# A change to a kernel

A Trainium2 kernel in raw Bass. Each change is traced through the code before it is run; then its result is given, and at the end why.

## The inputs

From the reference program:

~~~python
D_MODEL = 2048
BATCH = 1
SEQ = 128
DEPTH = 1
DEC_BATCH = 1
DEC_SEQ = 128
PAST_LEN = 128
GRID_W = 64
NA_HEADS = 8
HEAD_DIM = 128
NA_WIDTH = NA_HEADS * HEAD_DIM
FOURIER_GROUPS = 4
FOURIER_GROUP_DIM = 256
FOURIER_WIDTH = FOURIER_GROUPS * FOURIER_GROUP_DIM
WIN_ROWS_MAX = 8
WIN_COLS = 16
N_GROUPS = 4
EXPERTS_PER_GROUP = 4
N_EXPERTS = N_GROUPS * EXPERTS_PER_GROUP
TOP_K_FINE = 2
EXPERT_HIDDEN = 512
N_MOD = 6
IN_WIDTH = FOURIER_WIDTH + 3 * NA_WIDTH + 2 * D_MODEL
Q_BLOCK = 128
EPS = 1e-6
NEG_INF = -1e30
kernel_name = "hybrid_fnet_natten_hmoe_diffusion_step"
_drawn_inputs = setup_inputs
def setup_inputs(seed: int = 0) -> dict:
    key = jax.random.key(seed)
    ks = jax.random.split(key, 24)
    f32 = jnp.float32
    def nrm(k, shape, scale):
        return jax.random.normal(k, shape, f32) * scale
    cache_shape = (DEC_BATCH, DEPTH, PAST_LEN, NA_HEADS, HEAD_DIM)
    return {
        "x_prompt": nrm(ks[0], (BATCH, SEQ, D_MODEL), 1.0),
        "x_sample": nrm(ks[1], (DEC_BATCH, DEC_SEQ, D_MODEL), 1.0),
        "cache_k_ctx": nrm(ks[2], cache_shape, 1.0),
        "cache_v_ctx": nrm(ks[3], cache_shape, 1.0),
        "c": nrm(ks[4], (DEC_BATCH, D_MODEL), 1.0),
        "c_ctx": nrm(ks[5], (D_MODEL,), 1.0),
        "norm1_g": 1.0 + nrm(ks[6], (DEPTH, D_MODEL), 0.02),
        "norm2_g": 1.0 + nrm(ks[7], (DEPTH, D_MODEL), 0.02),
        "w_ada": nrm(ks[8], (DEPTH, D_MODEL, N_MOD * D_MODEL), 0.5 * D_MODEL ** -0.5),
        "b_ada": nrm(ks[9], (DEPTH, N_MOD * D_MODEL), 0.01),
        "w_in": nrm(ks[10], (DEPTH, D_MODEL, IN_WIDTH), D_MODEL ** -0.5),
        "b_in": nrm(ks[11], (DEPTH, IN_WIDTH), 0.01),
        "w_fourier": nrm(ks[12], (DEPTH, FOURIER_WIDTH, D_MODEL), FOURIER_WIDTH ** -0.5),
        "w_na_o": nrm(ks[13], (DEPTH, NA_WIDTH, D_MODEL), NA_WIDTH ** -0.5),
        "rpb": nrm(ks[14], (DEPTH, NA_HEADS, 2 * WIN_ROWS_MAX - 1, 2 * WIN_COLS - 1), 0.02),
        "w_out": nrm(ks[15], (DEPTH, D_MODEL, D_MODEL), D_MODEL ** -0.5),
        "w_router_group": nrm(ks[16], (DEPTH, D_MODEL, N_GROUPS), D_MODEL ** -0.5),
        "b_router_group": nrm(ks[17], (DEPTH, N_GROUPS), 0.01),
        "w_router_expert": nrm(ks[18], (DEPTH, D_MODEL, N_EXPERTS), D_MODEL ** -0.5),
        "b_router_expert": nrm(ks[19], (DEPTH, N_EXPERTS), 0.01),
        "w_exp_gate": nrm(ks[20], (DEPTH, N_EXPERTS, D_MODEL, EXPERT_HIDDEN), D_MODEL ** -0.5),
        "w_exp_up": nrm(ks[21], (DEPTH, N_EXPERTS, D_MODEL, EXPERT_HIDDEN), D_MODEL ** -0.5),
        "w_exp_down": nrm(ks[22], (DEPTH, N_EXPERTS, EXPERT_HIDDEN, D_MODEL), EXPERT_HIDDEN ** -0.5),
        "final_norm_g": 1.0 + nrm(ks[23], (D_MODEL,), 0.02),
    }
def setup_inputs(seed=0):
    import zlib
    import numpy as np
    out = dict(_drawn_inputs(seed))
    spreads = {}
    factors = {'cache_k_ctx': 2.994,
     'norm1_g': 2.919,
     'norm2_g': 6.919,
     'b_ada': 4.295,
     'b_in': 6.191,
     'rpb': 8.0,
     'b_router_group': 8.0,
     'b_router_expert': 8.0,
     'final_norm_g': 2.877}
    for name, (base, spread) in spreads.items():
        noise = np.random.default_rng([zlib.crc32(name.encode()), seed]).standard_normal(out[name].shape)
        drawn = base * np.exp(spread * noise) if base else spread * noise
        out[name] = __import__('jax').numpy.asarray(drawn.astype(out[name].dtype))
    for name, factor in factors.items():
        out[name] = (out[name] * factor).astype(out[name].dtype)
    return out
~~~

## The kernel

This version passes the check below. Parts that the changes do not touch are left out, as marked.

~~~python
from contextlib import ExitStack
import numpy as np
import concourse.bass as bass
from concourse import mybir
ALU = mybir.AluOpType
ACT = mybir.ActivationFunctionType
F32 = mybir.dt.float32
F32R = mybir.dt.float32r
X = mybir.AxisListType.X
P = 128
TOK = 128
NS = 2
D = 2048
KD = D // P
COL = 512
HEADS, HD = 8, 128
NA = HEADS * HD
FW, FG, FGD = 1024, 4, 256
KF = FW // P
GRID_W, ROWS, WIN = 64, 2, 16
# ... lines 21 to 24 left out
LOAD_K, UNIT_K = 4, 2
RAW, AHEAD = 4, 4
ARAW = 4
MRAW = 11
SCRATCH = 4096
CHUNK_UNITS = KD // UNIT_K
# ... lines 31 to 51 left out
def shape_constants():
# ... lines 53 to 62 left out
    col = np.arange(GRID_W)
    start = np.clip(col - WIN // 2, 0, GRID_W - WIN)
    ok = (col[None, :] >= start[:, None]) & (col[None, :] < start[:, None] + WIN)
# ... lines 66 to 93 left out
def backbone_step(nc, x_prompt, x_sample, cache_k, cache_v, c, c_ctx, norm1_g, norm2_g, w_ada, b_ada,
                  w_in, b_in, w_fourier, w_na_o, rpb, w_out, w_rg, b_rg, w_re, b_re, w_gate, w_up,
                  w_down, final_g, constants, routing, y_prompt, y_sample, new_k, new_v):
    ada_v = w_ada.rearrange("l (p k) n -> p (l k) n", k=KD)
# ... lines 98 to 112 left out
    shift_rows = nc.dram_tensor("shift_rows", [NS, D], F32, kind="Internal").ap()
    gate_rows = nc.dram_tensor("gate_rows", [NS, D], F32, kind="Internal").ap()
    norm_rows = nc.dram_tensor("norm_rows", [NS, D], F32, kind="Internal").ap()
    with ExitStack() as ctx:
# ... lines 117 to 133 left out
        w_hi = own("w_hi", [P, AHEAD, UNIT_K, COL], F32R)
        w_lo = own("w_lo", [P, AHEAD, UNIT_K, COL], F32R)
        raw = own("raw", [P, RAW, LOAD_K, COL])
        mraw = place("mraw", [P, 2 * RAW, LOAD_K * COL], M)
        A, F, B = region(32 * KB), region(32 * KB), region(16 * KB)
        x0 = place("x0", [P, NS, D], A)
        araw = place("araw", [P, ARAW, LOAD_K, COL], F)
# ... lines 141 to 143 left out
        t_hi = place("t_hi", [P, NS, D], H, F32R)
        t_lo = place("t_lo", [P, NS, D], H + 16 * KB, F32R)
# ... lines 146 to 149 left out
        x1 = place("x1", [P, NS, D], F)
        ga2b = place("ga2b", [P, NS, D], F + 16 * KB)
# ... lines 152 to 160 left out
        squares = place("squares", [P, D], B)
# ... lines 162 to 172 left out
        fa = [place(f"fa{half}", [P, FG * NS, TOK], A + (4 + 16 * half) * KB) for half in range(2)]
# ... lines 174 to 191 left out
        mraw_g = place("mraw_g", [P, LOAD_K * COL], G)
# ... lines 193 to 204 left out
        mraw_x = own("mraw_x", [P, LOAD_K * COL])
        mraw_y = own("mraw_y", [P, LOAD_K * COL])
        mraw_a = place("mraw_a", [P, 2, LOAD_K * COL], A + 16 * KB)
        mraw_f = place("mraw_f", [P, 2, LOAD_K * COL], F + 16 * KB)
        cpad = own("cpad", [P, KD, 32])
# ... lines 210 to 232 left out
        bank = [ctx.enter_context(nc.psum_tensor(f"bank{i}", [P, COL], F32)) for i in range(8)]
        ada_done = sem("ada_done")
        raw_landed = [sem(f"raw_landed{i}") for i in range(RAW)]
        raw_done = [sem(f"raw_done{i}") for i in range(RAW)]
# ... lines 237 to 277 left out
        comb_step, exp_arg, exp_ready = sem("comb_step"), sem("exp_arg"), sem("exp_ready")
        silu_ready, hid_ready = sem("silu_ready"), sem("hid_ready")
        routing_in, chosen_ready, rank_done, rounds_ready = (
            sem("routing_in"), sem("chosen_ready"), sem("rank_done"), sem("rounds_ready"))
        pick_ready, pickT_done, pickT_ready, slot_w_done, slot_w_ready = (
            sem("pick_ready"), sem("pickT_done"), sem("pickT_ready"), sem("slot_w_done"), sem("slot_w_ready"))
        gather_done, xg_ready, hT_done, hidT_ready = (
            sem("gather_done"), sem("xg_ready"), sem("hT_done"), sem("hidT_ready"))
        key_moved, tail_step = sem("key_moved"), sem("tail_step")
        ga2_ready, y_scaled, x2_ready, yv_ready = sem("ga2_ready"), sem("y_scaled"), sem("x2_ready"), sem("yv_ready")
        down_done, dhi_ready, d_ready = sem("down_done"), sem("dhi_ready"), sem("d_ready")
        scatter_done, y_added = sem("scatter_done"), sem("y_added")
        gfin_done, ga2_done, y_ready, out_sent, kv_sent = (
            sem("gfin_done"), sem("ga2_done"), sem("y_ready"), sem("out_sent"), sem("kv_sent"))
        y_ready_act, x2_squared = sem("y_ready_act"), sem("x2_squared")
        dve_step, act_step = sem("dve_step"), sem("act_step")
        P0_CHUNKS, BLOCKS = 6, 4
        L_LOOP = P0_CHUNKS * (BLOCKS - 1)
        L_MAIN = 4 * P0_CHUNKS
        L_MERGE = L_MAIN + 4 * (8 - P0_CHUNKS)
        L_OUT = L_MERGE + 4 * 12
        L_ALL = L_OUT + 4 * 4
        A_SUPER = 32
        L_LAST_ADA = L_LOOP + 96 - A_SUPER
        LATE_ADA = 4
        PROJ_COLS = [FW, FW + NA, FW + 2 * NA, FW + COL, FW + NA + COL, FW + 2 * NA + COL, 0, COL]
        SHIFT1, SCALE1, GATE1, SHIFT2, SCALE2, GATE2 = range(6)
        ring_order = ["dense"] * (L_LOOP + 1)
        for l in range(L_LOOP, L_ALL):
            ring_order += ["ada"] * (l < L_LAST_ADA - LATE_ADA) + ["dense"] * (l + 1 < L_ALL)
        ring_order += ["ada"] * LATE_ADA
# ... lines 309 to 316 stand in the diff
        ADA_LEAD = 1
        def super_end(super_chunk):
            return L_LOOP + 16 * (super_chunk - GATE1) + 15 - ADA_LEAD
        def supers_at(l):
            pair = range(l - L_LOOP, l - L_LOOP + 2) if (l - L_LOOP) % 2 == 0 else ()
            return [A_SUPER + i for i in pair if i < L_LAST_ADA - LATE_ADA - L_LOOP]
        def chunk_of(l):
            if l < L_MAIN:
                return l % P0_CHUNKS, l // P0_CHUNKS, 4
            if l < L_MERGE:
                return P0_CHUNKS + (l - L_MAIN) // 4, (l - L_MAIN) % 4, 4
            if l < L_OUT:
                i, w = (l - L_MERGE) // 12, (l - L_MERGE) % 12
                if w < 8:
                    return 8 + 4 * i + w // 4, w % 4, 4
                return 10 + 4 * i + (w - 8) // 2, w % 2, 2
            return 24 + (l - L_OUT) // 4, (l - L_OUT) % 4, 4
        def banks_of(chunk):
            pair = (chunk + 1) % 2
            return 2 * pair, 2 * pair + 1
# ... lines 337 to 344 left out
        SP_DENSE = L_OUT + RAW
# ... lines 346 to 355 left out
        ONCE, ONCE_AT = 4, 2 * RAW
# ... lines 357 to 359 left out
            return n if n < ONCE_AT else n - ONCE
        def load_at(place):
            return place if place < ONCE_AT else place + ONCE
        def slab(n):
            if single_use(n):
                return (mraw_a[:, 0], mraw_a[:, 1], mraw_f[:, 0], mraw_f[:, 1])[n - ONCE_AT]
            slot = place_in_ring(n) % MRAW
            return mraw[:, slot] if slot < 2 * RAW else (mraw_g, mraw_x, mraw_y)[slot - 2 * RAW]
        def landed(n):
            return part_landed[ARAW + n - ONCE_AT] if single_use(n) else mraw_landed[place_in_ring(n) % MRAW]
        def landed_value(r, n):
            if single_use(n):
                return r * 48 + 16
            slot, turn = place_in_ring(n) % MRAW, place_in_ring(n) // MRAW
            return r * 16 * len(range(slot, LOADS - ONCE - LAST_PIECES, MRAW)) + 16 * turn + 16
        def piece_value(r, n):
            return ADA_PARTS + r * 32 + 32 if n < ARAW else r * 48 + 48
        def used_value(r, n):
            return r * LOADS + n + 1
        def round_count(engine):
# ... lines 380 to 393 stand in the diff
            if l < L_MERGE:
                view, col = in_v, PROJ_COLS[chunk]
            elif l < L_OUT:
                i, kind = (chunk - 8) // 4, (chunk - 8) % 4
                view = (in_v, in_v, na_v, fo_v)[kind]
                col = i * COL + (FW + 3 * NA, FW + 3 * NA + D, 0, 0)[kind]
# ... lines 400 to 407 stand in the diff
            for s in range(NS):
                sp.dma_start(x0[:, s], x_v[s]).then_inc(x_in, 16)
            def ada_block_load(b, j):
                n = 8 * b + j
                if n >= ARAW:
                    sp.wait_ge(ada_done, n - ARAW + 1)
                for m in (SHIFT1, SCALE1):
                    sp.dma_start(araw[:, n % ARAW, 2 * m:2 * m + 2],
                                 ada_v[:, 2 * j:2 * j + 2, m * D + b * COL:m * D + (b + 1) * COL]).then_inc(part_landed[n % ARAW], 16)
            for j in range(8):
                ada_block_load(0, j)
            dense_load(sp, 0)
            for b in range(1, BLOCKS):
                for i in range(P0_CHUNKS):
                    if i < 4:
                        ada_block_load(b, 2 * i)
                        ada_block_load(b, 2 * i + 1)
                    dense_load(sp, P0_CHUNKS * (b - 1) + i + 1)
            for l in range(L_LOOP, SP_DENSE - 1):
                if l < L_LAST_ADA - LATE_ADA:
                    ada_super_load(sp, A_SUPER + l - L_LOOP)
                dense_load(sp, l + 1)
            def expert_load(n, view, row, col):
                sp.dma_start(slab(n).rearrange("p (a m) -> p a m", a=1),
                             view[:, row:row + 1, col:col + D]).then_inc(landed(n), 16)
            def slot_free(r, n):
                place = place_in_ring(n)
                if place >= MRAW:
                    sp.wait_ge(loads_used, used_value(r, load_at(place - MRAW)))
                else:
                    last = range(place, LOADS - ONCE, MRAW)[-1]
                    sp.wait_ge(loads_used, used_value(r - 1, load_at(last)))
                sp.sem_inc(slots_freed, 1)
            def gate_up_loads(r, i, q, up):
                for x in range(PAIR):
                    n = 2 * gate_up_unit(i, q, up) + x
                    slot_free(r, n)
                    expert_load(n, (gate_v, up_v)[up], i * PAIR + x, q * LOAD_K * COL)
            def down_loads(r, i):
                for k in range(KE):
                    for x in range(PAIR):
                        n = 2 * down_unit(i, k) + x
                        slot_free(r, n)
                        expert_load(n, down_v, (i * PAIR + x) * KE + k, 0)
            def last_down_loads(r):
                for q in range(D // COL):
                    for half in range(2):
                        n = 2 * down_unit(PAIRS - 1, q) + half
                        slot_free(r, n)
                        for x in range(PAIR):
                            row = ((PAIRS - 1) * PAIR + x) * KE + 2 * half
                            sp.dma_start(slab(n)[:, 2 * x * COL:(2 * x + 2) * COL].rearrange("p (k m) -> p k m", k=2),
                                         down_v[:, row:row + 2, q * COL:(q + 1) * COL]).then_inc(part_landed[2 * q + half], 16)
            rounds_end = sp.alloc_register("rounds_end")
            sp.reg_mov(rounds_end, 1)
            with sp.Fori(0, rounds_end) as r:
                def first_gate_up_load(n):
                    expert_load(n, (gate_v, up_v)[n // 2 % 2], n % 2, n // 4 * LOAD_K * COL)
                first_gate_up_load(13)
# ... lines 467 to 472 stand in the diff
                    sp.wait_ge(unit_used, 2 * L_ALL - 2 + n % 2 * 2)
                    first_gate_up_load(n)
                first_gate_up_load(9)
# ... lines 476 to 483 stand in the diff
                slot_free(r, 15)
                first_gate_up_load(15)
                for i in range(1, PAIRS):
                    for q in range(2):
                        for up in range(2):
                            gate_up_loads(r, i, q, up)
                    down_loads(r, i - 1)
                    for q in (2, 3):
                        for up in range(2):
                            gate_up_loads(r, i, q, up)
                last_down_loads(r)
                sp.wait_ge(x2_squared, r * 8 + 8)
                sp.sem_inc(slots_freed, 1)
                for place in range(MRAW):
                    slot_free(r + 1, load_at(place))
            sp.wait_ge(y_ready_act, 1)
            sp.dma_start(y_v[0][:, 0:2 * COL], x1[:, 0, 0:2 * COL]).then_inc(out_sent, 16)
            for s in range(NS):
                sp.wait_ge(y_ready, s + 1)
                sp.dma_start(y_v[s][:, 2 * COL:4 * COL], x1[:, s, 2 * COL:4 * COL]).then_inc(out_sent, 16)
            sp.wait_ge(out_sent, 16 * NS * 2)
            sp.wait_ge(kv_sent, 32)
        @block.gpsimd
        def _(pool):
            nc.gpsimd.memset(rpbpad[:], 0.0).then_inc(pads_zero, 1)
            nc.gpsimd.memset(cpad[:], 0.0).then_inc(pads_zero, 1)
# ... lines 510 to 531 left out
            def load_bin(n):
# ... lines 533 to 535 left out
                col = PROJ_COLS[n] if n < 8 else FW + 3 * NA + n % 2 * D + (n - 8) // 2 * COL
                if n >= 2:
                    pool.wait_ge(chunk_read, read)
                pool.dma_start(bin_[:, n % 2], b_in[0, col:col + COL].partition_broadcast(P)).then_inc(bin_landed[n % 2], 16)
# ... lines 540 to 544 left out
            def gate1_bias_row():
# ... lines 546 to 548 left out
                for row in range(NS):
                    pool.dma_start(gbrow[row:P:32], b_ada[0, 2 * D:3 * D].rearrange("(j c) -> j c", j=4)).then_inc(bias_row_in, 16)
# ... lines 551 to 605 left out
            pool.dma_start(shp[:, NS:NS + 1], b_ada[0:1, 3 * D:4 * D].rearrange("a (p k) -> p a k", k=KD)).then_inc(shift_in, 16)
# ... lines 607 to 612 left out
            for row in (NS, 16 + NS):
                pool.dma_start(garow[row:P:32, 1], b_ada[0, 5 * D:6 * D].rearrange("(j c) -> j c", j=4)).then_inc(bias2_row_in, 16)
            for row in (GFIN_ROW, 16 + GFIN_ROW):
                pool.dma_start(garow[row:P:32, 1], final_g.rearrange("(j c) -> j c", j=4)).then_inc(bias2_row_in, 16)
            for row in range(NS):
                for n, src in enumerate((b_ada[0, 4 * D:5 * D], norm2_g[0])):
# ... lines 619 to 626 left out
            pool.wait_ge(unit_used, 2 * L_OUT)
            for s in range(NS):
                pool.dma_start(x1[:, s], x_v[s]).then_inc(x1_in, 16)
            for n in range(D // COL):
                fetch_gate_rows(n)
                fetch_norm_rows(n)
            pool.wait_ge(routing_in, 16)
            pool.wait_ge(rpb_staged, 16 * HEADS + 16)
        @block.tensor
        def _(pe):
            def ada_block(b, j):
                n = 8 * b + j
                if j == 0 and b == 1:
                    pe.wait_ge(vecT_ready, 1)
                if j == 0 and b >= 2:
                    pe.wait_ge(mod_ready, b - 1)
                pe.wait_ge(part_landed[n % ARAW], ada_landed_count(n))
                for g in range(4):
                    last = nc.tensor.matmul(bank[7 - b % 2][32 * g:32 * g + 32], cpad[:, 2 * j + g % 2], araw[:, n % ARAW, g],
                                            start=j == 0, stop=j == 7)
                last.then_inc(ada_done, 1)
            def ada_super(a):
                n = ADA_AT[a]
                super_chunk, k = GATE1 + (a - A_SUPER) // KD, (a - A_SUPER) % KD
                if k == 0:
                    if super_chunk == GATE1:
# ... lines 653 to 663 stand in the diff
                n, u = DENSE_AT[l], 2 * l + half
# ... lines 665 to 671 stand in the diff
                    for s in range(NS):
                        o = bank[banks_of(chunk)[s]][:]
                        nc.tensor.matmul(o, hi[:, k, s], wh, start=k == first, stop=False)
                        nc.tensor.matmul(o, hi[:, k, s], wl, start=False, stop=False)
                        last = nc.tensor.matmul(o, lo[:, k, s], wh, start=False, stop=k == final)
                last.then_inc(unit_used, 1)
# ... lines 678 to 684 stand in the diff
                        for t in range(UNIT_K):
                            k, u = LOAD_K * quad + UNIT_K * half + t, 2 * l + half
                            wh, wl = w_hi[:, u % AHEAD, t], w_lo[:, u % AHEAD, t]
                            nc.tensor.matmul(o, m_hi[:, k, s], wh, start=False, stop=False)
                            nc.tensor.matmul(o, m_hi[:, k, s], wl, start=False, stop=False)
                            last = nc.tensor.matmul(o, m_lo[:, k, s], wh, start=False, stop=k == LOAD_K * quads - 1)
                    last.then_inc(unit_used, 1)
            def banks_free(l):
                chunk, quad, _ = chunk_of(l)
                if l < L_MAIN:
                    if l >= 2:
                        pe.wait_ge(chunk_read, l - 1)
                elif quad == 0:
                    pe.wait_ge(chunk_read, reads(chunk - 2))
            def mod_block(b):
                pe.wait_ge(modrow_ready, b + 1)
                for t in range(COL // P):
                    last = nc.tensor.matmul(bank[7 - b % 2][:, 4 * t:4 * t + 4], modrow[:, t * P:(t + 1) * P],
                                            cst_all[:, C_SELM:C_SELM + 4], start=True, stop=True)
                last.then_inc(modT_done, 1)
# ... lines 705 to 797 left out
            def dft_channels(o):
# ... lines 799 to 805 left out
                for cs in range(2):
                    cols = (slice(0, COS), slice(COS, TOK))[cs]
                    for half in range(2):
                        last = nc.tensor.matmul(bank[(5, 4, 6, 5)[o]][:, 2 * NS * cols.start:2 * NS * cols.stop],
                                                dftc[:, half, cs, hh * P:(hh + 1) * P],
                                                fa[half][:, 2 * NS * gp:2 * NS * (gp + 1), cols], start=half == 0, stop=half == 1)
# ... lines 812 to 849 left out
            for l in range(L_LOOP, L_ALL - 1):
# ... lines 851 to 855 left out
                if l >= L_OUT and l < L_OUT + 4:
                    pe.wait_ge(m_ready, 2 * (l - L_OUT) + 2)
                unit(l, 0)
                if l > L_LOOP:
                    for a in supers_at(l):
                        ada_super(a)
# ... lines 862 to 877 left out
                if l > L_MERGE + 12 and l <= L_OUT + 1 and (l - L_MERGE) % 12 == 1:
                    merged_transposes((l - L_MERGE) // 12 - 1)
                if l >= L_OUT + 4 and l % 4 == 2:
                    x1_transposes((l - L_OUT) // 4 - 1, 1)
                unit(l, 1)
                if l == L_LOOP:
                    for a in supers_at(l):
                        ada_super(a)
                if l > L_OUT and l % 4 == 0:
                    x1_transposes((l - L_OUT) // 4 - 1, 0)
# ... lines 888 to 891 left out
                if l == ROUTER_AT + 2:
                    shift_logits()
                for h in range(HEADS):
                    if l == HEAD_AT[h] and l - 1 in HEAD_AT:
                        head_transposes(h)
                for h in range(HEADS):
                    if l == HEAD_AT[h] + 2:
                        transpose_probs(h)
                if DFT_AT <= l < DFT_AT + 4:
                    dft_positions(2 * (l - DFT_AT) + 1)
                if DFT_AT + 4 <= l < DFT_AT + 6:
                    dft_channels(2 * (l - DFT_AT - 4) + 1)
                if l == SHIFT_AT:
                    mod_super(0)
                if l == super_end(SCALE2) + 2:
                    mod_super(1)
            last_load(L_ALL - 1)
            x1_transposes(3, 0)
            for s in range(NS):
                router(2, s)
            x1_transposes(3, 1)
            for s in range(NS):
                router(3, s).then_inc(route_done, 1)
            for a in (92, 93):
                ada_super(a)
            pe.wait_ge(chosen_ready, 1)
            before, ones = cst_route[:, R_BEFORE:R_ONES], cst_route[:, R_ONES:R_SLOT]
            both = chosen[:].rearrange("p s e -> p (s e)")
            nc.tensor.matmul(bank[0][:, 0:2 * NE], before, both, start=True, stop=False)
            nc.tensor.matmul(bank[0][:, NE:2 * NE], ones, chosen[:, 0], start=False, stop=True)
            nc.tensor.matmul(bank[0][:, 2 * NE:4 * NE], ones, both, start=True, stop=True).then_inc(rank_done, 1)
            for a in (94, 95):
                ada_super(a)
            R = round_count(pe)
            with pe.Fori(0, R) as r:
                def ga2_rows(n):
                    if n == 0:
                        pe.wait_ge(rows_split, r * 2 + 2)
                        pe.wait_ge(pickT_ready, r * 4 + 4)
                    if n >= 2:
                        pe.wait_ge(ga2_ready, r * 4 + n - 1)
                    for s in range(NS):
                        last = broadcast(n, s, garow_r, bank[4 + 2 * (n % 2) + s])
                    last.then_inc(ga2_done, 1)
                def gather(g, f, out):
                    for kk in range(2):
                        k = 2 * f + kk
                        for part in range(2):
                            for s in range(NS):
# ... lines 941 to 976 left out
                def gate_up(i, q, up):
# ... lines 978 to 987 left out
                    for kk in range(LOAD_K):
                        if up == 0 and i == 0 and kk % 2 == 0:
                            pe.wait_ge(xg_ready, r * 32 + 2 * q + kk // 2 + 1)
                        for x in range(PAIR):
                            e = 2 * (i % 2) + x
                            last = nc.tensor.matmul(out[x * CAP:(x + 1) * CAP], xg[:, q * LOAD_K + kk, e * CAP:(e + 1) * CAP],
                                                    slab(2 * unit + x)[:, kk * COL:(kk + 1) * COL],
                                                    start=q == 0 and kk == 0, stop=q == 3 and kk == LOAD_K - 1)
                            if kk == LOAD_K - 1:
# ... lines 997 to 1010 left out
                def down(i, k):
# ... lines 1012 to 1022 left out
                    for n in range(D // COL):
                        for x in range(PAIR):
# ... lines 1025 to 1027 left out
                            if n == D // COL - 1:
# ... lines 1029 to 1031 left out
                def down_quarter(n):
# ... lines 1033 to 1038 left out
                    for k in range(KE):
                        half = k // 2
                        if k % 2 == 0:
                            pe.wait_ge(part_landed[2 * n + half], piece_value(r, 2 * n + half))
                        for x in range(PAIR):
                            at = (2 * x + k % 2) * COL
                            last = nc.tensor.matmul(bank[n][x * CAP:(x + 1) * CAP],
                                                    hidT[:, i % 2, k, x * CAP:(x + 1) * CAP],
                                                    slab(2 * unit + half)[:, at:at + COL], start=k == 0, stop=k == KE - 1)
# ... lines 1048 to 1117 left out
                    next_group(i, 6)
                hidden_transposes(PAIRS - 1)
                slot_weights(PAIRS - 1)
                down_quarter(0)
                down_quarter(1)
                scatter(PAIRS - 1, 0)
                final_row(0)
                down_quarter(2)
                scatter(PAIRS - 1, 1)
                final_row(1)
                scatter(PAIRS - 1, 2)
                final_row(2)
                down_quarter(3)
                scatter(PAIRS - 1, 3)
                final_row(3)
                pe.wait_ge(x2_ready, r * 8 + 8)
                pe.wait_ge(yv_ready, r * 6 + 6)
        @block.scalar
        def _(act):
            step = Tally(act, act_step)
# ... lines 1138 to 1147 stand in the diff
                              else c.rearrange("a (p k) -> p (a k)", k=KD)).then_inc(cond_in, 16)
            for n, src in enumerate((b_ada[0, 0:2 * D], b_ada[0, 3 * D:5 * D])):
                act.dma_start(vecrows[2 * KD * n:2 * KD * (n + 1)], src.rearrange("(r c) -> r c", c=P)
                              ).then_inc(rows_in, 16)
            for n, src in enumerate((norm1_g, norm2_g)):
                act.dma_start(vecrows[(4 + n) * KD:(5 + n) * KD], src.rearrange("l (r c) -> (l r) c", c=P)
                              ).then_inc(rows_in, 16)
            act.wait_ge(cond_in, 32)
            act.wait_ge(pads_zero, 2)
            for row in (0, 16):
                ins = nc.scalar.activation(cpad[:, :, row:row + NS].rearrange("p k s -> p s k"), ccol[:], ACT.Silu)
            ins.then_inc(cpad_ready, 1)
            act.wait_ge(x_in, 32)
            for s in range(NS):
                ins = nc.scalar.activation(squares[:], x0[:, s], ACT.Square, accum_out=rms[:, s:s + 1])
                if s == 0:
                    step.mark(ins)
                    step.settle()
            ins.then_inc(squares_done, 1)
            def root(col, n):
                act.wait_ge(var_ready, n)
                nc.scalar.activation(rms[:, col + 2:col + 4], rms[:, col:col + 2], ACT.Sqrt).then_inc(root_ready, 1)
# ... lines 1170 to 1186 left out
                act.wait_ge(ada_done, 8 * b + 8)
                if b:
                    act.wait_ge(modT_done, b)
                nc.scalar.activation(modrow[:], bank[7 - b % 2][:], ACT.Copy).then_inc(modrow_ready, 1)
            for n in range(5):
                transposed(n)
            for b in range(BLOCKS):
                u = 2 * P0_CHUNKS * b
                evac_block_rows(b)
                high(u)
                if b:
                    act.wait_ge(h_ready, 2 * b)
                act.wait_ge(mod_ready, b + 1)
                modulate(b)
                high(u + 1)
                if b == 0:
                    transposed(5)
                    transposed(6)
                    transposed(7)
                for n in range(2, 2 * P0_CHUNKS if b < BLOCKS - 1 else AHEAD):
# ... lines 1207 to 1213 stand in the diff
                if n:
                    act.wait_ge(shift_out, 32)
                nc.scalar.activation(modrow[:], bank[7][:], ACT.Copy).then_inc(modrow_ready, 1)
                act.wait_ge(modrow_ready, BLOCKS + 1 + n)
                act.sem_inc(ada_evac, 1)
            def evac_gate1_rows():
                super_done(GATE1)
                nc.scalar.activation(garow[:, 0], bank[7][:], ACT.Copy).then_inc(garow_ready, 1)
                act.wait_ge(garow_ready, 1)
                act.sem_inc(ada_evac, 1)
            def evac_qk(h):
                act.wait_ge(qk_done, h + 1)
                nc.scalar.activation(qkT[:].rearrange("p c t -> p (c t)"), bank[4][:], ACT.Copy).then_inc(qkT_ready, 1)
            def exponentials(h):
                act.wait_ge(scores_ready, h + 1)
                if h:
                    act.wait_ge(prT_done, h)
                nc.scalar.activation(prb[:, 0], scr[:, 0], ACT.Exp, bias=smx[:, 0:1], accum_out=smx[:, 2:3])
                nc.scalar.activation(prb[:, 1:3], scr[:, 1:3], ACT.Exp, bias=smx[:, 1:2], accum_out=smx[:, 3:4]
                                     ).then_inc(exp_done, 1)
# ... lines 1234 to 1277 left out
            for l in range(L_LOOP, L_ALL):
                if l == L_OUT:
# ... lines 1280 to 1293 left out
                if l > L_MERGE + 12 and l <= L_OUT + 1 and (l - L_MERGE) % 12 == 1:
# ... lines 1295 to 1301 left out
                if l >= L_OUT and l + RAW < L_ALL:
                    dense_load(act, l + RAW)
                if L_ALL <= l + RAW < L_ALL + LATE_ADA:
                    ada_super_load(act, 96 - LATE_ADA + l + RAW - L_ALL)
# ... lines 1306 to 1308 left out
                if l > L_OUT and l % 4 == 0:
                    for s in range(NS):
                        x1_squares((l - L_OUT) // 4 - 1, s)
                if l >= L_OUT + 4 and l % 4 == 2:
                    x1_transposed((l - L_OUT) // 4 - 1, 1)
                if l >= L_OUT + 4 and l % 4 == 1:
                    x1_transposed((l - L_OUT) // 4 - 1, 0)
                    for s in range(NS):
                        token_high((l - L_OUT) // 4 - 1, s)
# ... lines 1318 to 1320 left out
                if L_MERGE < l < L_OUT and (l - L_MERGE) % 12 in (4, 8):
# ... lines 1322 to 1339 left out
            with act.Fori(0, round_count(act)) as r:
# ... lines 1341 to 1385 left out
                def outputs_high(i):
                    first_bank = 0 if i == PAIRS - 1 else 4
                    act.wait_ge(slot_w_ready, r * PAIRS + i + 1)
                    for n in range(D // COL):
# ... lines 1390 to 1393 left out
                        elif n < D // COL - 1:
# ... lines 1395 to 1404 left out
                    if i == PAIRS - 1:
                        x2_squares(D // COL - 1)
# ... lines 1407 to 1417 left out
                for n in range(D // COL):
# ... lines 1419 to 1423 left out
                    next_group(i, 0)
                    outputs_high(i - 1)
                    next_group(i, 4)
                silu(PAIRS - 1)
                load_sqrt_table()
                hidden(PAIRS - 1)
                slot_weights(PAIRS - 1)
                outputs_high(PAIRS - 1)
            act.sem_inc(squares_done, 1)
            root(8, 3)
            act.wait_ge(rinv_ready, 2)
            for s in range(NS):
                nc.scalar.activation(x1[:, s, 0:2 * COL], yv[:, s, 0:2 * COL], ACT.Copy, scale=rms[:, 10 + s:11 + s]
                                     ).then_inc(y_ready_act, 1)
            act.wait_ge(y_ready_act, NS)
            act.dma_start(y_v[1][:, 0:2 * COL], x1[:, 1, 0:2 * COL]).then_inc(out_sent, 16)
        @block.vector
        def _(dve):
            step = Tally(dve, dve_step)
            v = nc.vector
# ... lines 1444 to 1452 stand in the diff
            def inverse_rms(col, n):
                var, y, t = rms[:, col:col + 2], rms[:, col + 2:col + 4], rms[:, 12:14]
                v.tensor_scalar(var, var, 1.0 / D, EPS, ALU.mult, ALU.add).then_inc(var_ready, 1)
                dve.wait_ge(root_ready, n)
                chained(v.reciprocal(y, y))
                chained(v.tensor_tensor(t, y, y, ALU.mult))
                chained(v.scalar_tensor_tensor(out=t, in0=t, scalar=-0.5, in1=var, op0=ALU.mult, op1=ALU.mult))
                chained(v.scalar_tensor_tensor(out=y, in0=t, scalar=1.5, in1=y, op0=ALU.add, op1=ALU.mult))
            dve.wait_ge(consts_in, 32)
            dve.wait_ge(squares_done, 1)
            inverse_rms(0, 1)
            for s in range(NS):
                chained(v.tensor_scalar(diag[:, s], ident, rms[:, 2 + s:3 + s], None, ALU.mult))
            dve.sem_inc(diag_ready, 1)
            dve.wait_ge(vecT_done, 1)
            v.tensor_copy(vecT[:].rearrange("p v k -> p (v k)"), bank[6][:, 0:6 * KD]).then_inc(vecT_ready, 1)
            dve.wait_ge(vecT_ready, 1)
            def split_h(b, s):
                hi = h_hi[:, 4 * b:4 * b + 4, s]
                if s:
# ... lines 1473 to 1502 left out
            def add_partial(l):
                chunk, quad, _ = chunk_of(l)
                col = PROJ_COLS[chunk]
                dve.wait_ge(unit_used, 2 * l + 2)
                if quad == 0:
# ... lines 1508 to 1510 left out
                for s, b in enumerate(banks_of(chunk)):
                    total = uqkv[:, s, col:col + COL]
                    ins = v.tensor_tensor(total, bank[b][:], total if quad else bin_[:, chunk % 2], ALU.add)
                ins.then_inc(chunk_read, 1)
            def read_chunk(chunk):
                l = (L_MAIN + 4 * (chunk - P0_CHUNKS) + 3 if chunk < 8 else
                     L_MERGE + 12 * ((chunk - 8) // 4) + (3, 7, 9, 11)[chunk % 4] if chunk < 24 else L_OUT + 4 * (chunk - 24) + 3)
                b0, b1 = banks_of(chunk)
                dve.wait_ge(unit_used, 2 * l + 2 - (l == L_ALL - 1))
                if chunk < 8:
                    dve.wait_ge(bin_landed[chunk % 2], 16 * (chunk // 2) + 16)
                    col = PROJ_COLS[chunk]
                    for s, b in ((0, b0), (1, b1)):
                        ins = v.tensor_tensor(uqkv[:, s, col:col + COL], bank[b][:], bin_[:, chunk % 2], ALU.add)
# ... lines 1525 to 1689 left out
            for l in range(L_LOOP, L_ALL + 1):
# ... lines 1691 to 1694 left out
                elif l > L_MAIN:
                    chunk, quad, quads = chunk_of(l - 1)
                    if quad == quads - 1:
# ... lines 1698 to 1715 left out
                if l > L_MERGE + 12 and l <= L_OUT + 1 and (l - L_MERGE) % 12 == 1:
# ... lines 1717 to 1732 left out
                if L_OUT + 4 <= l < L_ALL and l % 4 == 2:
                    token_low((l - L_OUT) // 4 - 1)
# ... lines 1735 to 1762 left out
            dve.wait_ge(chosen_ready, 1)
            dve.wait_ge(rank_done, 1)
            all_keys, counts = key[:].rearrange("p s e -> p (s e)"), rt[:, 0:NE]
            most, more, above = rt[:, 16:17], rt[:, 17:18], rt[:, 20:23]
            step.mark(v.tensor_reduce(counts, bank[0][:, 2 * NE:4 * NE].rearrange("p (s e) -> p e s", s=NS), X, ALU.add))
            step.mark(v.scalar_tensor_tensor(out=all_keys, in0=bank[0][:, 0:2 * NE], scalar=1000.0,
                                             in1=chosen[:].rearrange("p s e -> p (s e)"), op0=ALU.add, op1=ALU.mult))
            step.settle()
            step.mark(v.tensor_reduce(most, counts, X, ALU.max))
            step.mark(v.tensor_scalar(all_keys, all_keys, -1000.0, None, ALU.add))
            step.settle()
            chained(v.tensor_tensor(above, most.to_broadcast([P, 3]), cst_route[:, R_CAPS:R_ALL], ALU.is_gt))
            chained(v.tensor_reduce(more, above, X, ALU.add))
            v.tensor_scalar(rounds[:], more, 1.0, None, ALU.add).then_inc(rounds_ready, 1)
            def build_pick(e, count):
                for s in range(NS):
                    ins = v.tensor_tensor(pick[:, s, e:e + count],
                                          cst_route[:, R_SLOT:R_RANK].unsqueeze(1).to_broadcast([P, count, CAP]),
                                          key[:, s, e:e + count].unsqueeze(2).to_broadcast([P, count, CAP]), ALU.is_equal)
                ins.then_inc(pick_ready, 1)
# ... lines 1783 to 1789 stand in the diff
            with dve.Fori(0, R) as r:
                def evac_gather(g, f, source):
                    dve.wait_ge(gather_done, r * 32 + 8 * g + f + 1)
                    dve.wait_ge(rbi_ready, r * 4 + g + 1)
                    out = xg[:, 2 * f:2 * f + 2]
                    v.tensor_tensor(out, source[:].rearrange("p (k c) -> p k c", k=2),
                                    rbi[:, 0:1].to_broadcast([P, 2, EPG * CAP]), ALU.mult).then_inc(xg_scaled, 1)
                    dve.wait_ge(xg_scaled, r * 32 + 8 * g + f + 1)
                    dve.wait_ge(u_ready, r * 32 + 8 * g + f + 1)
                    v.tensor_tensor(out, out, ub[f % 2][:], ALU.add).then_inc(xg_ready, 1)
                def split_garow():
                    dve.wait_ge(garow_ready, 2)
                    v.tensor_copy(row_hi[:], garow[:, 1]).then_inc(rows_split, 1)
                    dve.wait_ge(rows_split, r * 2 + 1)
                    v.scalar_tensor_tensor(out=garow_r, in0=row_hi[:].bitcast(F32), scalar=cst_all[:, C_LOW:C_LOW + 1],
                                           in1=garow[:, 1], op0=ALU.mult, op1=ALU.add).then_inc(rows_split, 1)
                def next_group(i, f):
                    if i % 2 and i < PAIRS - 1:
                        for j in (f, f + 1):
                            evac_gather((i + 1) // 2, j, bank[(0, 1, 0, 1, 0, 1, 6, 7)[j]])
# ... lines 1810 to 1928 left out
_OUTS = [(1, TOK, D), (1, TOK, D), (1, 1, TOK, HEADS, HD), (1, 1, TOK, HEADS, HD)]
# ... lines 1930 to 1946 left out
~~~

## The check

Each version is built for the chip and then run in the instruction-level simulator with its race detector on. The run must end, and the outputs must be finite and agree with the reference within bounds. A version can fail by a data race, a semaphore race, a deadlock, NaN or inf, wrong values, a read of memory that it has not written, or a refusal by the build. The simulator fills memory that was never written with NaN and refuses most reads of bytes that still belong to an earlier tile.

## Change 1, to the kernel above

~~~diff
--- before.py
+++ after.py
@@ -309,8 +309,16 @@
         ADA_AT = [None] * A_SUPER + [n for n, kind in enumerate(ring_order) if kind == "ada"]
         DENSE_AT = [n for n, kind in enumerate(ring_order) if kind == "dense"]
         RING_LOADS = len(ring_order)
+        RING_CUT = DENSE_AT[L_OUT]
+        ring_slots = [n % RAW if n < RING_CUT else (n - RING_CUT) % (RAW - 1) for n in range(RING_LOADS)]
+        def ring_slot(n):
+            return ring_slots[n]
+        def ring_turn(n):
+            return ring_slots[:n].count(ring_slots[n])
+        def slot_end(slot):
+            return 8 * ring_slots.count(slot)
         def landed_count(n):
-            return 16 * (n // RAW) + 16
+            return 16 * ring_turn(n) + 16
         def ada_landed_count(n):
             return 32 * (n // ARAW) + 32
         ADA_PARTS = 32 * (A_SUPER // ARAW)
@@ -380,14 +388,14 @@
             engine.wait_ge(rounds_ready, 1)
             return engine.value_load(rounds[0:1, 0:1], min_val=1, max_val=NS * TOK // CAP)
         def slot_released(queue, n):
-            if n >= RAW:
-                queue.wait_ge(raw_done[n % RAW], 8 * (n // RAW))
+            if ring_turn(n):
+                queue.wait_ge(raw_done[ring_slot(n)], 8 * ring_turn(n))
         def ada_super_load(queue, a):
             n = ADA_AT[a]
             super_chunk, k = GATE1 + (a - A_SUPER) // KD, (a - A_SUPER) % KD
             slot_released(queue, n)
-            queue.dma_start(raw[:, n % RAW].rearrange("p (a k) n -> p a (k n)", a=1),
-                            ada_v[:, k:k + 1, super_chunk * D:(super_chunk + 1) * D]).then_inc(raw_landed[n % RAW], 16)
+            queue.dma_start(raw[:, ring_slot(n)].rearrange("p (a k) n -> p a (k n)", a=1),
+                            ada_v[:, k:k + 1, super_chunk * D:(super_chunk + 1) * D]).then_inc(raw_landed[ring_slot(n)], 16)
         def dense_load(queue, l):
             n = DENSE_AT[l]
             chunk, quad, _ = chunk_of(l)
@@ -400,8 +408,8 @@
             else:
                 view, col = out_v, (chunk - 24) * COL
             slot_released(queue, n)
-            queue.dma_start(raw[:, n % RAW], view[:, LOAD_K * quad:LOAD_K * quad + LOAD_K, col:col + COL]
-                            ).then_inc(raw_landed[n % RAW], 16)
+            queue.dma_start(raw[:, ring_slot(n)], view[:, LOAD_K * quad:LOAD_K * quad + LOAD_K, col:col + COL]
+                            ).then_inc(raw_landed[ring_slot(n)], 16)
         block = ctx.enter_context(nc.Block())
         @block.sync
         def _(sp):
@@ -467,6 +475,8 @@
                 first_gate_up_load(14)
                 sp.wait_ge(chunk_read, reads(21))
                 first_gate_up_load(12)
+                sp.wait_ge(raw_done[RAW - 1], slot_end(RAW - 1))
+                first_gate_up_load(2 * RAW - 1)
                 sp.wait_ge(unit_used, 2 * L_ALL - 4)
                 first_gate_up_load(8)
                 for n in (0, 2, 1, 3):
@@ -476,8 +486,8 @@
                 sp.wait_ge(route_done, NS)
                 first_gate_up_load(10)
                 first_gate_up_load(11)
-                for n in range(RAW):
-                    sp.wait_ge(raw_done[n], 8 * (RING_LOADS // RAW))
+                for n in range(RAW - 1):
+                    sp.wait_ge(raw_done[n], slot_end(n))
                     first_gate_up_load(RAW + n)
                 sp.wait_ge(rounds_ready, 1)
                 sp.reg_load(rounds_end, rounds[0:1, 0:1])
@@ -653,11 +663,11 @@
                         pe.wait_ge(mod_ready, BLOCKS - 1)
                     else:
                         pe.wait_ge(ada_evac, super_chunk - GATE1)
-                pe.wait_ge(raw_landed[n % RAW], landed_count(n))
+                pe.wait_ge(raw_landed[ring_slot(n)], landed_count(n))
                 for g in range(4):
-                    last = nc.tensor.matmul(bank[7][32 * g:32 * g + 32], cpad[:, k], raw[:, n % RAW, g],
+                    last = nc.tensor.matmul(bank[7][32 * g:32 * g + 32], cpad[:, k], raw[:, ring_slot(n), g],
                                             start=k == 0, stop=k == KD - 1)
-                last.then_inc(raw_done[n % RAW], 8)
+                last.then_inc(raw_done[ring_slot(n)], 8)
             def unit(l, half):
                 chunk, quad, quads = chunk_of(l)
                 first, final = (LOAD_K * quad, LOAD_K * quad + 3) if l < L_MAIN else (0, LOAD_K * quads - 1)
@@ -665,7 +675,7 @@
                 hi, lo = ((h_hi, h_lo) if chunk >= 8 and l < L_OUT and (chunk - 8) % 4 < 2 or l < L_MERGE else
                           (m_hi, m_lo) if l >= L_OUT else
                           (o_hi, o_lo) if (chunk - 8) % 4 == 2 else (f_hi, f_lo))
-                pe.wait_ge(raw_done[n % RAW], 8 * (n // RAW) + 4 * half + 4)
+                pe.wait_ge(raw_done[ring_slot(n)], 8 * ring_turn(n) + 4 * half + 4)
                 for t in range(UNIT_K):
                     k = LOAD_K * quad + UNIT_K * half + t
                     wh, wl = w_hi[:, u % AHEAD, t], w_lo[:, u % AHEAD, t]
@@ -678,7 +688,7 @@
             def last_load(l):
                 chunk, quad, quads = chunk_of(l)
                 n = DENSE_AT[l]
-                pe.wait_ge(raw_done[n % RAW], 8 * (n // RAW) + 8)
+                pe.wait_ge(raw_done[ring_slot(n)], 8 * ring_turn(n) + 8)
                 for s in range(NS):
                     o = bank[banks_of(chunk)[s]][:]
                     for half in range(2):
@@ -1138,10 +1148,10 @@
             def high(u):
                 n = DENSE_AT[u // 2]
                 if u % 2 == 0:
-                    act.wait_ge(raw_landed[n % RAW], landed_count(n))
+                    act.wait_ge(raw_landed[ring_slot(n)], landed_count(n))
                 if u >= AHEAD:
                     act.wait_ge(unit_used, u - AHEAD + 1)
-                r = raw[:, n % RAW, (u % 2) * UNIT_K:(u % 2) * UNIT_K + UNIT_K]
+                r = raw[:, ring_slot(n), (u % 2) * UNIT_K:(u % 2) * UNIT_K + UNIT_K]
                 nc.scalar.activation(w_hi[:, u % AHEAD], r, ACT.Copy).then_inc(hi_ready, 1)
             for s in range(NS):
                 act.dma_start(ccol[:, s], (c_ctx, c)[s].rearrange("(p k) -> p k", k=KD) if s == 0
@@ -1207,7 +1217,7 @@
                     high(u + n)
             def super_done(super_chunk):
                 n = ADA_AT[A_SUPER + KD * (super_chunk - GATE1) + KD - 1]
-                act.wait_ge(raw_done[n % RAW], 8 * (n // RAW) + 8)
+                act.wait_ge(raw_done[ring_slot(n)], 8 * ring_turn(n) + 8)
             def evac_mod_rows(super_chunk, n):
                 super_done(super_chunk)
                 act.wait_ge(modT_done, BLOCKS + n)
@@ -1444,9 +1454,9 @@
             def low(u):
                 n = DENSE_AT[u // 2]
                 dve.wait_ge(hi_ready, u + 1)
-                r = raw[:, n % RAW, (u % 2) * UNIT_K:(u % 2) * UNIT_K + UNIT_K]
+                r = raw[:, ring_slot(n), (u % 2) * UNIT_K:(u % 2) * UNIT_K + UNIT_K]
                 v.tensor_tensor(w_lo[:, u % AHEAD], r, w_hi[:, u % AHEAD].bitcast(F32), ALU.subtract
-                                ).then_inc(raw_done[n % RAW], 4)
+                                ).then_inc(raw_done[ring_slot(n)], 4)
             def chained(ins):
                 step.mark(ins)
                 step.settle()
@@ -1783,7 +1793,7 @@
             build_pick(0, EPG)
             token_low(3, (1,))
             n = ADA_AT[95]
-            dve.wait_ge(raw_done[n % RAW], 8 * (n // RAW) + 8)
+            dve.wait_ge(raw_done[ring_slot(n)], 8 * ring_turn(n) + 8)
             dve.wait_ge(bias2_row_in, 64)
             v.tensor_tensor(garow[:, 1], garow[:, 1], bank[7][:], ALU.add).then_inc(garow_ready, 1)
             R = round_count(dve)
~~~

### Trace

1. The hunks, in order.
   - Constants: adds `RING_CUT`, `ring_slots`, `ring_slot`, `ring_turn`, `slot_end`; `landed_count` now uses the turn.
   - `slot_released`, `ada_super_load`, `dense_load`: slot of `raw` and indices of `raw_landed` and `raw_done` come from the new map.
   - SP: `first_gate_up_load(2 * RAW - 1)` (load 7) moves earlier, behind `raw_done[3]`; the later loop covers slots 0 to 2.
   - PE: `ada_super`, `unit`, `last_load` renamed indices and counts.
   - ACT: `high`, `super_done`. DVE: `low`, and the wait for ada 95.

2. Ring constants. `L_LOOP` = 18, `L_MAIN` = 24, `L_MERGE` = 32, `L_OUT` = 80, `L_ALL` = 96, `L_LAST_ADA` = 82. `ring_order` starts with 19 dense loads. For l = 18..77 an ada and a dense follow, for l = 78..94 a dense alone, then 4 adas. That is 96 dense + 64 ada = 160 loads. `DENSE_AT[l]` is l up to 18, 2l - 18 for l = 19..78, then 139 (l=79), 140 (l=80), ..., 155 (l=95). Adas 92 to 95 are n = 156..159. `RING_CUT` = 140.

3. Slots. Below 140, n % 4 gives 35 loads a slot. From 140 the 20 loads go (n - 140) % 3: slot 0 gets 7, slot 1 gets 7, slot 2 gets 6. `slot_end` is 336, 336, 328 and 280, all above zero. Each load adds 8 to `raw_done` (two `low` of 4, or one ada of 8) and 16 to `raw_landed`. The turn formulas match these sums: n = 140 has turn 35, landed value 576, release 280. Early trips agree with the old code: n = 3 has turn 0 and no wait, n = 4 has turn 1 and waits for 8. The counts close.

4. Is the early load 7 safe? Slot 3's last occupant is n = 139, dense l = 79. SP waits `raw_done[3]` >= 280, which both `low` calls of l = 79 complete. `low` waits `hi_ready`, so ACT's read of that slot is finished too. No later load uses slot 3. How `mraw` slot 7 lies against `raw` depends on left-out placement lines, but the same semaphore guarded it before. The landing semaphore is `mraw_landed[7]`, unchanged. This closes by `sp.wait_ge(raw_done[RAW - 1], slot_end(RAW - 1))`.

5. Loads issued by SP at the cut: dense l = 80..83, n = 140..143. Slots are 0, 1, 2, 0, with prior occupants 136, 137, 138 and 140. The first three are the same as with four slots. n = 143 now waits for load 80's splits, at 8*36 = 288 on slot 0. ACT and DVE produce these without needing load 83. It closes, with a shorter prefetch.

6. Loads issued by ACT: at iteration l = 80..91 it runs `dense_load(act, l + RAW)`, n = 144..155. The previous occupant of n in the three-slot ring is n - 3, so load l + 4 waits for load l + 1, where four slots gave load l. Is the high part of load l + 1 already issued? The prologue runs `high` for units 36..39, loads 18 and 19, before iteration 18. With `AHEAD` = 4 units the lead is two loads, so loads up to l + 1 are split before iteration l if the unprinted body keeps that lead. DVE then finishes `low`. At l = 80, n = 144 in slot 1 waits for n = 141, l = 81. This holds as far as the printed lines show. SP's n = 143 and ACT's n = 146 share slot 0, and ACT's wait for turn 37 (296) needs n = 143 fully split, so the two queues cannot mix their landings.

7. Late adas: `if L_ALL <= l + RAW < L_ALL + LATE_ADA` issues ada 92..95 at ACT iterations 92..95.
   - n = 156: offset 16, slot 1, prior n = 153 (dense 93).
   - n = 157: slot 2, prior n = 154 (dense 94).
   - n = 158: slot 0, prior n = 155 (dense 95), split by the lead of step 6.
   - n = 159: offset 19, slot 1, prior n = 156, which is ada 92.
   
   The last is new in kind: with four slots n = 159 followed n = 155, a dense load released by DVE.

8. What value does ACT wait for at l = 95? `ring_turn(159)` is 35 plus n = 141, 144, 147, 150, 153, 156, giving 41, so `wait_ge(raw_done[1], 328)`. The loads up to n = 153 bring slot 1 to 320. The last 8 come only from `last.then_inc(raw_done[ring_slot(n)], 8)` in `ada_super(92)`.

9. When does PE run `ada_super(92)`? `supers_at` admits i < 82 - 4 - 18 = 60, adas 32..91, so ada 92 is not in the loop. It comes in `for a in (92, 93)`, after `last_load(L_ALL - 1)`, `x1_transposes(3, 0)`, `router(2, s)`, `x1_transposes(3, 1)` and `router(3, s).then_inc(route_done, 1)`. MATMULs keep program order in the Trainium skill's "TensorE: Matmul & The Clock Gate"; PE pulls only LDWEIGHTS ahead, so a later matmul does not pass these.

10. Does anything before it need ACT past iteration 95? In ACT's loop `x1_transposed` and `token_high` take index (l - L_OUT)//4 - 1; at l = 93 and 94 this is 2. Index 3 would fall at l = 97 and 98, outside `range(L_LOOP, L_ALL)`. Quarter 3 of x1 exists only after load 95 is multiplied and DVE reads chunk 27. Hence ACT's share of quarter 3, transposed evacuation for `router(3, s)` and token highs, stands after the loop, in left-out lines. DVE's printed `token_low(3, (1,))` is likewise in its tail.

11. The cycle: ACT at l = 95 holds its in-order stream on `raw_done[1]` >= 328. PE cannot reach `ada_super(92)` until `router(3, s)` has its tokens. Those need ACT work behind the held wait. Can another engine raise `raw_done[1]`? DVE's `low` covers dense loads only, all already counted in 320. SP issues no late ada. Nothing breaks the cycle, and timing does not matter.

12. The renamed counts, early load 7 and dense ring all close. The one fault is the slot of ada 95 falling on ada 92, met on every schedule. The router's waits and ACT's tail are unprinted, which leaves little doubt given the index pattern. The forecast is a hang near the end of the dense ring, before the expert rounds.

Verdict before the run: it deadlocks (chance of passing: 5 in 100).

### Result

The version deadlocked.

~~~text
DeadlockException: Deadlock detected!
simulate(): machine quiescent with 46 timeline(s) still parked — deadlock:
  core 0 I-10313: parked on SemWait { wait: SyncWait { sync_type: semaphore, id: 96, ant_name: Some("barrier_Pool_Activation_PE_DVE_SP_gather"), wait_mode: sem_ge_imm, wait_value: Some(4), wait_reg: None }, receive_overhead_ns: 8 }
  core 0 I-5089: parked on SemWait { wait: SyncWait { sync_type: semaphore, id: 208, ant_name: Some("x1T_ready"), wait_mode: sem_ge_imm, wait_value: Some(7), wait_reg: None }, receive_overhead_ns: 29 }
  core 0 I-551: parked on SemWait { wait: SyncWait { sync_type: semaphore, id: 196, ant_name: Some("route_done"), wait_mode: sem_ge_imm, wait_value: Some(2), wait_reg: None }, receive_overhead_ns: 0 }
[cut]
~~~

## Trying a fix

Steps 7 to 11 of the trace found this fault: ada 95 (n = 159) needs ada 92's slot. The message's `route_done` wait for 2 and `x1T_ready` wait for 7 are likely SP and PE, held behind ACT. Three slots can hold only three late adas.

~~~diff
--- before.py
+++ after.py
@@ -300,5 +300,5 @@
         A_SUPER = 32
         L_LAST_ADA = L_LOOP + 96 - A_SUPER
-        LATE_ADA = 4
+        LATE_ADA = 3
         PROJ_COLS = [FW, FW + NA, FW + 2 * NA, FW + COL, FW + NA + COL, FW + 2 * NA + COL, 0, COL]
         SHIFT1, SCALE1, GATE1, SHIFT2, SCALE2, GATE2 = range(6)
@@ -923,5 +923,5 @@
             for s in range(NS):
                 router(3, s).then_inc(route_done, 1)
-            for a in (92, 93):
+            for a in (93,):
                 ada_super(a)
             pe.wait_ge(chosen_ready, 1)
~~~

Ada 92 becomes n = 139, issued by SP and multiplied at l = 78. `RING_CUT` becomes 141, and n = 157 to 159 follow dense loads 93 to 95, so ACT waits for no tail matmul. Slot 3 ends with ada 92 at 280, keeping load 7 early. Dense load 80 now follows 79 in slot 0, which should close. A left-out line that assumes four late adas is the main risk, a modest one. Chance of passing: 88 in 100.

The patched version passed the check.

The pass confirms that the patched version ends with agreeing outputs; it was not run on a chip. The patch cures the cycle: every late ada now follows a dense load. The new map, the smaller ring and the early load 7 stay. Given up: load 7 waits for PE's `ada_super(92)`, and dense load 80 waits for load 79's splits, where it had followed n = 136. The limit of three late adas holds only while ACT issues them before its quarter-3 work: issuing ada 95 after that work, likely in left-out lines, should also break the cycle, though this was not run.

## Why change 1 failed

The deciding rule comes from the code's waits: an in-order engine must not wait for a release that depends on its own later work. Before the change, ada 95 followed dense 95 in slot 3, so its release needed no late ada. The Trainium skill's "Debugging Trainium Hangs" names unsatisfiable semaphore waits as a cause, so a chip would hang too (not run).

The trace in hindsight. The forecast was right, by the real cause, and steps 8 to 11 decided it. The patched version's pass bears them out.

Step 10 placed ACT's quarter-3 work after the loop, in left-out lines; the stall fits that. The printed part of the message does not show ACT's own wait on `raw_done[1]`, so that wait rests on the printed code and on the patch's pass. Step 6 assumed that the unprinted loop body keeps the two-load lead. The patched version still relies on that lead, and its pass supports it without showing it directly. Step 4 relied on left-out placement for `mraw` slot 7; the pass raised nothing against it, with slot 3's last user now an ada.

To carry over. When a ring shared by several consumers loses a slot, recompute the previous occupant of every late load. Check that the engine waiting for its release is not itself needed, for its own later work, before the releasing instruction can run.
